# A change to a kernel

A Trainium2 kernel in Tile for eight cores. Each change is traced through the code before it is run; then its result is given, and at the end why.

## The inputs

From the reference program:

~~~python
D_MODEL = 1024
BATCH = 1
SEQ = 2048
DEPTH = 1
CHUNK = 64
POOL_WIDTH = D_MODEL // 2
POOL_WINDOWS = (2, 4, 8, 16)
N_POOL_GROUPS = len(POOL_WINDOWS)
POOL_GROUP = POOL_WIDTH // N_POOL_GROUPS
SB_WIDTH = D_MODEL - POOL_WIDTH
SB_HEAD_DIM = 64
SB_HEADS = SB_WIDTH // SB_HEAD_DIM
Q_BLOCK = 128
D_FF = 4 * D_MODEL
PLE_DIM = 256
IN_WIDTH = POOL_WIDTH + 3 * SB_WIDTH
EPS = 1e-6
kernel_name = "hybrid_pool_stickbreaking_block"
_drawn_inputs = setup_float32
def setup_float32(seed: int = 0) -> dict:
    key = jax.random.key(0)
    ks = jax.random.split(key, 20)
    f32 = jnp.float32
    def nrm(k, shape, fan_in):
        return jax.random.normal(k, shape, f32) * (fan_in ** -0.5)
    def gain(k, shape):
        return 1.0 + 0.05 * jax.random.normal(k, shape, f32)
    return {
        "x": jax.random.normal(ks[0], (BATCH, SEQ, D_MODEL), f32),
        "p": jax.random.normal(ks[1], (DEPTH, BATCH, SEQ, PLE_DIM), f32),
        "g_mix_pre": gain(ks[2], (DEPTH, D_MODEL)),
        "w_in": nrm(ks[3], (DEPTH, D_MODEL, IN_WIDTH), D_MODEL),
        "w_pool": nrm(ks[4], (DEPTH, N_POOL_GROUPS, POOL_GROUP, POOL_GROUP), POOL_GROUP),
        "pool_scale": gain(ks[5], (DEPTH, POOL_WIDTH)),
        "g_sb": gain(ks[6], (DEPTH, SB_WIDTH)),
        "w_out": nrm(ks[7], (DEPTH, D_MODEL, D_MODEL), D_MODEL),
        "g_mix_post": gain(ks[8], (DEPTH, D_MODEL)),
        "g_mlp_pre": gain(ks[9], (DEPTH, D_MODEL)),
        "w_up": nrm(ks[10], (DEPTH, D_MODEL, D_FF), D_MODEL),
        "w_down": nrm(ks[11], (DEPTH, D_FF, D_MODEL), D_FF),
        "g_mlp_post": gain(ks[12], (DEPTH, D_MODEL)),
        "w_ple_gate": nrm(ks[13], (DEPTH, D_MODEL, D_MODEL), D_MODEL),
        "w_ple_proj": nrm(ks[14], (DEPTH, PLE_DIM, D_MODEL), PLE_DIM),
        "g_ple": gain(ks[15], (DEPTH, D_MODEL)),
    }
def setup_float32(seed=0):
    import zlib
    import numpy as np
    out = dict(_drawn_inputs(seed))
    spreads = {}
    factors = {}
    for name, (base, spread) in spreads.items():
        noise = np.random.default_rng([zlib.crc32(name.encode()), seed]).standard_normal(out[name].shape)
        drawn = base * np.exp(spread * noise) if base else spread * noise
        out[name] = __import__('jax').numpy.asarray(drawn.astype(out[name].dtype))
    for name, factor in factors.items():
        out[name] = (out[name] * factor).astype(out[name].dtype)
    return out
def setup_inputs():
    return {k: jnp.asarray(v).astype(jnp.bfloat16) for k, v in setup_float32(0).items()}
~~~

## The kernel

This version passes the check below.

~~~python
import numpy as np
import ml_dtypes
import concourse.bass as bass
from concourse import mybir
BF = mybir.dt.bfloat16
F32 = mybir.dt.float32
AF = mybir.ActivationFunctionType
ALU = mybir.AluOpType
GROUPS = [list(range(8))]
EPS = 1e-6
WINDOWS = (2, 4, 8, 16)
def input_shard_spec():
    return {}
def _tables():
    stat = np.zeros((128, 256), np.float32)
    stat[:, :128] = np.eye(128)
    t = np.arange(128)
    stat[:, 128:] = np.where(t[None, :] < t[:, None], 0.0, -30000.0)
    i = np.arange(128)
    own = np.zeros((8, 128, 4, 128), np.float32)
    halo = np.zeros((8, 32, 2, 4, 128), np.float32)
    d = i[None, :] - i[:, None]
    hd = i[None, :] - (np.arange(16)[:, None] - 16)
    for r in range(8):
        for g, w in enumerate(WINDOWS):
            cnt = np.minimum(128 * r + i + 1, w)[None, :]
            own[r, :, g] = np.where((d >= 0) & (d < w), 1.0 / cnt, 0.0) - (d == 0)
            if r > 0:
                halo[r, :16, 0, g] = np.where(hd < w, 1.0 / w, 0.0)
            halo[r, 16:, 1, g] = np.where(hd < w, 1.0 / w, 0.0)
    bf = ml_dtypes.bfloat16
    return stat.astype(bf), own.reshape(8, 128, 512).astype(bf), halo.reshape(8, 32, 1024).astype(bf)
def kernel(tc, ins, outs):
    nc = tc.nc
    x, p, out = ins["x"], ins["p"], outs[0]
    stat_np, own_np, halo_np = _tables()
    stat_d = nc.inline_tensor(stat_np, name="stat_tab")
    own_d = nc.inline_tensor(own_np, name="own_tab")
    halo_d = nc.inline_tensor(halo_np, name="halo_tab")
    pid = nc.sync.partition_id()
    from contextlib import ExitStack
    with ExitStack() as st:
        cst = st.enter_context(tc.sbuf_pool(name="cst", bufs=1))
        wk = st.enter_context(tc.sbuf_pool(name="wk", bufs=1))
        big = st.enter_context(tc.sbuf_pool(name="big", bufs=1))
        ps = st.enter_context(tc.psum_pool(name="ps", bufs=1))
        SLOT = 8192
        def place(slot, shape, dt, name, byte=0, bufs=1):
            return big.tile(shape, dt, name=name, tag=name, bufs=bufs, offset=slot * SLOT + byte)
        def psum(shape, dt, tag):
            bufs = {"z": 2, "tr": 1, "o": 1, "acc0": 1, "acc1": 1, "mm": 2}[tag]
            return ps.tile(shape, dt, name=tag, tag=tag, bufs=bufs)
        SY = mybir.DependencyInfo(mybir.DependencyClass.Sync, mybir.DependencyReason.DATA)
        def behind(load, inst):
            tc.add_manual_dep(load.ins, inst.ins.name, SY, reason="keeps the DMA queues short for an exchange")
        mh = cst.tile([128, 8], F32, name="mh")
        zero = cst.tile([128, 1], F32, name="zero")
        nc.gpsimd.memset(zero[:], 0.0)
        nc.gpsimd.memset(mh[:], -0.5)
        warm = cst.tile([128, 1], F32, name="warm")
        nc.scalar.activation(warm[:], zero[:], AF.Sigmoid)
        xt = [cst.tile([128, 1024], BF, name=f"x{T}") for T in range(2)]
        xh = place(4, [32, 1024], BF, "xh", 6144)
        for T in range(2):
            nc.sync.dma_start(out=xt[T][:], in_=x[0, bass.ds(pid * 128 + 1024 * T, 128), :])
        stat = cst.tile([128, 256], BF, name="stat")
        nc.scalar.dma_start(out=stat[:], in_=stat_d[:, :])
        ident = stat[:, 0:128]
        dmask = stat[:, 128:256]
        grow = cst.tile([24, 128], BF, name="grow")
        nc.scalar.dma_start(out=grow[0:8, :], in_=ins["g_mix_pre"][0].rearrange("(k p) -> k p", p=128))
        nc.scalar.dma_start(out=grow[8:16, :], in_=ins["g_mlp_pre"][0].rearrange("(k p) -> k p", p=128))
        nc.scalar.dma_start(out=grow[16:20, :], in_=ins["g_sb"][0].rearrange("(k p) -> k p", p=128))
        nc.scalar.dma_start(out=grow[20:24, :], in_=ins["pool_scale"][0].rearrange("(k p) -> k p", p=128))
        w_in = ins["w_in"][0].rearrange("(k p) n -> p k n", p=128)
        w_up = ins["w_up"][0].rearrange("(k p) n -> p k n", p=128)
        w_dn = ins["w_down"][0].rearrange("(f j p) n -> f p j n", p=128, j=4)
        w_gt = ins["w_ple_gate"][0].rearrange("(k p) n -> p k n", p=128)
        win = []
        def load_win(lo, slot):
            w = place(slot, [128, 8, 512], BF, f"win{slot}")
            nc.sync.dma_start(out=w[:], in_=w_in[:, :, lo:lo + 512])
            win.append(w)
        load_win(512, 0)
        load_win(1024, 1)
        nc.sync.dma_start(out=xh[0:16, :], in_=x[0, bass.ds((pid * 128 + 2032) % 2048, 16), :])
        nc.sync.dma_start(out=xh[16:32, :], in_=x[0, bass.ds(pid * 128 + 1008, 16), :])
        load_win(1536, 2)
        load_win(0, 3)
        Mo = [place(7, [128, 512], BF, f"Mo{T}", 3072 + 1024 * T) for T in range(2)]
        Mh = place(7, [32, 2, 512], BF, "Mh", 5120)
        nc.sync.dma_start(out=Mo[0][:], in_=own_d[bass.ds(pid, 1), :, :].rearrange("o p c -> (o p) c"))
        nc.sync.dma_start(out=Mo[1][:], in_=own_d[1, :, :])
        nc.sync.dma_start(out=Mh[:].rearrange("p a b -> p (a b)"), in_=halo_d[bass.ds(pid, 1), :, :].rearrange("o p c -> (o p) c"))
        wpool = cst.tile([128, 4, 128], BF, name="wpool")
        nc.sync.dma_start(out=wpool[:], in_=ins["w_pool"][0].rearrange("g c d -> c g d"))
        pt = [place(4, [128, 256], BF, f"pt{T}", 4608 + 512 * T) for T in range(2)]
        for T in range(2):
            nc.sync.dma_start(out=pt[T][:], in_=p[0, 0, bass.ds(pid * 128 + 1024 * T, 128), :])
        wple = place(6, [128, 2, 1024], BF, "wple")
        nc.sync.dma_start(out=wple[:], in_=ins["w_ple_proj"][0].rearrange("(k p) n -> p k n", p=128))
        gbc = {}
        gbc["g_ple"] = place(6, [128, 1024], BF, "gple", 4096)
        for n in ("g_mix_post", "g_mlp_post"):
            gbc[n] = cst.tile([128, 1024], BF, name=n)
        def load_g(n, trig):
            behind(nc.sync.dma_start(out=gbc[n][:], in_=ins[n][0, :].partition_broadcast(128)), trig)
        wout = place(8, [128, 8, 1024], BF, "wout")
        def load_wout(trig):
            behind(nc.sync.dma_start(out=wout[:], in_=ins["w_out"][0].rearrange("(k p) n -> p k n", p=128)), trig)
        def load_up(fc, slot, nm="u", trig=None):
            w = place(slot, [128, 8, 512], BF, f"{nm}{fc}")
            d = nc.sync.dma_start(out=w[:], in_=w_up[:, :, fc * 512:(fc + 1) * 512])
            if trig is not None:
                behind(d, trig)
            return w
        def load_dn(fc, slot, nm="d", trig=None):
            w = place(slot, [128, 4, 1024], BF, f"{nm}{fc}")
            d = nc.sync.dma_start(out=w[:], in_=w_dn[fc])
            if trig is not None:
                behind(d, trig)
            return w
        def load_gt(n, slot, trig=None):
            w = place(slot, [128, 8, 512], BF, f"gt{n}")
            d = nc.sync.dma_start(out=w[:], in_=w_gt[:, :, n * 512:(n + 1) * 512])
            if trig is not None:
                behind(d, trig)
            return w
        rqk = [cst.tile([128, 8, 2, 128], BF, name=f"rqk{T}") for T in range(2)]
        rv = [cst.tile([128, 8, 64], BF, name=f"rv{T}") for T in range(2)]
        ro = [cst.tile([128, 8, 64], BF, name=f"ro{T}") for T in range(2)]
        def rsq(ms, w=1, scale2=None):
            rs = wk.tile([128, 8], F32, name="rs", tag="rs", bufs=6)[0:ms.shape[0], 0:w]
            nc.gpsimd.tensor_scalar(out=rs, in0=ms, scalar1=EPS, scalar2=None, op0=ALU.add)
            nc.gpsimd.tensor_tensor(out=rs, in0=rs, in1=mh[0:ms.shape[0], 0:w], op=ALU.pow)
            return rs
        def square(src, n, scale, ms):
            junk = wk.tile([128, 1024], BF, name="junk", tag="junk", bufs=1)
            nc.scalar.activation(junk[0:src.shape[0], 0:n], src, AF.Square, scale=scale, accum_out=ms)
        def msq():
            return wk.tile([128, 2], F32, name="ms", tag="ms", bufs=6)
        hnT = place(4, [128, 8, 288], BF, "hnT")
        hh = place(7, [128, 8, 32], BF, "hh", 7168)
        mqk = [place(5, [64, 8, 2, 128], BF, f"mqk{T}", 4096 * T) for T in range(2)]
        mv = [place(6, [128, 8, 64], BF, f"mv{T}", 6144 + 1024 * T) for T in range(2)]
        gT = cst.tile([128, 24], F32, name="gT")
        def norm(src, P):
            ms = msq()
            square(src, 1024, 1.0 / 32, ms[0:P, 0:1])
            rs = rsq(ms[0:P, 0:1])
            hn = wk.tile([128, 1024], BF, name="hn", tag="hn", bufs=2)
            nc.vector.tensor_scalar(out=hn[0:P, :], in0=src, scalar1=rs, scalar2=None, op0=ALU.mult)
            return hn
        def halo_T():
            dd["h"] = norm_T(hnH, 32, [], "mm")
        def halo_evac():
            nc.vector.tensor_tensor(out=hh[:], in0=dd["h"][:, :, 0:32], in1=gT[:, 0:8].unsqueeze(2).to_broadcast([128, 8, 32]), op=ALU.mult)
        def norm_T(hn, P, dst, tag="tr"):
            tp = psum([128, 8, 128], BF, tag)
            for k in range(8):
                nc.tensor.transpose(tp[:, k, 0:P], hn[0:P, k * 128:(k + 1) * 128], ident[0:P, 0:P])
            for (lo, n, d) in dst:
                nc.vector.tensor_tensor(out=d, in0=tp[:, :, lo:lo + n], in1=gT[:, 0:8].unsqueeze(2).to_broadcast([128, 8, n]), op=ALU.mult)
            return tp
        colA = (16, 160)
        def qk(T, c):
            c0 = colA[T]
            q4 = psum([128, 4, 128], F32, "mm")
            for h in range(4):
                for k in range(8):
                    nc.tensor.matmul(q4[:, h, :], lhsT=win[c][:, k, h * 128:(h + 1) * 128], rhs=hnT[:, k, c0:c0 + 128], start=(k == 0), stop=(k == 7))
            mv_ = mqk[T][:, :, c, :].rearrange("p (j g) t -> p g j t", g=2)
            nc.vector.tensor_copy(mv_[:, 0], q4[0:64])
            nc.scalar.copy(mv_[:, 1], q4[64:128])
        def vproj(T):
            c0 = colA[T]
            v = psum([128, 512], F32, "mm")
            for k in range(8):
                nc.tensor.matmul(v[:], lhsT=hnT[:, k, c0:c0 + 128], rhs=win[2][:, k, :], start=(k == 0), stop=(k == 7))
            nc.vector.tensor_copy(mv[T][:], v[:].rearrange("p (h c) -> p h c", h=8))
        om = [cst.tile([128, 8, 64], BF, name=f"om{T}") for T in range(2)]
        def send_qkv(cc, T, sem):
            i1 = cc.remote_dma_broadcast_einops(rqk[T][0:64].rearrange("p s c t -> p s (c t)"), mqk[T][:].rearrange("p s c t -> p s (c t)"), remote_sem=sem, rearrange="R p S f -> S p R f")
            i2 = cc.remote_dma_broadcast_einops(rv[T][:], mv[T][:], remote_sem=sem, rearrange="R p S f -> S p R f")
            cc.wait_inc(sem, i1 + i2, acquire=[rqk[T][:], rv[T][:]])
        def send_o(cc, T, sem):
            i2 = cc.remote_dma_broadcast_einops(ro[T][:], om[T][:], remote_sem=sem, rearrange="R p S f -> S p R f")
            cc.wait_inc(sem, i2, acquire=[ro[T][:]])
        class Piece:
            pass
        def attention(after):
            pieces = []
            for T in range(2):
                for r in range(8):
                    blk = Piece()
                    blk.R = blk.o = None
                    lst = [(T, r + 1)] + ([(0, 8)] if T else [])
                    for pi, (Tk, nb) in enumerate(lst):
                        q = Piece()
                        q.blk, q.T, q.r, q.Tk, q.nb = blk, T, r, Tk, nb
                        q.first, q.last = pi == 0, pi == len(lst) - 1
                        pieces.append(q)
            osm = [wk.tile([128, 8, 64], F32, name=f"os{T}", tag="os", bufs=1) for T in range(1)] * 2
            mso = [cst.tile([128, 8], F32, name=f"mso{T}") for T in range(2)]
            def Z(q):
                blk, n = q.blk, q.nb * 128
                R = q.R = wk.tile([128, 1025], F32, name="R", tag="R", bufs=4)
                if q.first:
                    nc.gpsimd.memset(R[:, n:n + 1], 1.0)
                for c0 in reversed(range(0, q.nb, 4)):
                    c1 = min(c0 + 4, q.nb)
                    z = psum([128, 512], F32, "z")
                    w = (c1 - c0) * 128
                    has = q.first and c1 == q.nb
                    nc.tensor.matmul(z[:, 0:w], lhsT=rqk[q.T][:, q.r, 0, :], rhs=rqk[q.Tk][:, c0:c1, 1, :], start=True, stop=not has)
                    if has:
                        nc.tensor.matmul(z[:, w - 128:w], lhsT=ident, rhs=dmask, start=False, stop=True)
                    nc.scalar.activation(R[:, c0 * 128:c0 * 128 + w], z[:, 0:w], AF.Sigmoid, scale=-0.125)
            def S(q):
                R, n = q.R, q.nb * 128
                if not q.first:
                    nc.vector.tensor_copy(R[:, n:n + 1], q.blk.R[:, 0:1])
                rv_ = R[:, 0:n][:, ::-1]
                nc.vector.tensor_tensor_scan(out=rv_, data0=rv_, data1=zero[:].to_broadcast([128, n]), initial=1.0 if q.first else R[:, n:n + 1], op0=ALU.mult, op1=ALU.add)
                q.blk.R = R
                q.a = wk.tile([128, 1024], BF, name="a", tag="a", bufs=4)
                nc.gpsimd.tensor_tensor(out=q.a[:, 0:n], in0=R[:, 1:n + 1], in1=R[:, 0:n], op=ALU.subtract)
            def TR(q):
                tp = psum([128, 8, 128], BF, "tr")
                for j in range(q.nb):
                    nc.tensor.transpose(tp[:, j, :], q.a[:, j * 128:(j + 1) * 128], ident)
                q.aT = wk.tile([128, 8, 128], BF, name="aT", tag="aT", bufs=2)
                nc.scalar.copy(q.aT[:, 0:q.nb, :], tp[:, 0:q.nb, :])
            ends = ({3: 0, 7: 4}, {3: 0, 6: 4, 7: 7})
            cur = {}
            def AV(q):
                T, r = q.T, q.r
                if q.first and (r == 0 or r - 1 in ends[T]):
                    cur["o"] = psum([128, 4, 64], F32, "o")
                    cur["lo"] = r
                o, lo = cur["o"], cur["lo"]
                for j in range(q.nb):
                    nc.tensor.matmul(o[:, r - lo, :], lhsT=q.aT[:, j, :], rhs=rv[q.Tk][:, j, :], start=q.first and j == 0, stop=q.last and j == q.nb - 1)
                q.o = o
            def batch(q):
                return q.last and q.r in ends[q.T]
            def N1(q):
                lo, hi = ends[q.T][q.r], q.r + 1
                nc.vector.tensor_copy(osm[q.T][:, lo:hi, :], q.o[:, 0:hi - lo, :])
            def N2(q):
                for r in range(ends[q.T][q.r], q.r + 1):
                    square(osm[q.T][:, r, :], 64, 0.125, mso[q.T][:, r:r + 1])
            def N3(q):
                lo, hi = ends[q.T][q.r], q.r + 1
                q.rs = rsq(mso[q.T][:, lo:hi], hi - lo)
            def N4(q):
                lo, hi = ends[q.T][q.r], q.r + 1
                nc.vector.tensor_tensor(out=om[q.T][:, lo:hi, :], in0=osm[q.T][:, lo:hi, :], in1=q.rs.unsqueeze(2).to_broadcast([128, hi - lo, 64]), op=ALU.mult)
                if q.r == 7:
                    after(q.T)
            steps, nA = [], None
            N, LA = len(pieces), 3
            def add(cost, f, i):
                if 0 <= i < N:
                    steps.append((cost * pieces[i].nb, lambda: f(pieces[i])))
            def late(f, i):
                if 0 <= i < N and batch(pieces[i]):
                    steps.append((0, lambda: f(pieces[i])))
            for j in range(LA):
                add(128, Z, j)
                add(0, S, j)
            for i in range(N + 2):
                add(128, Z, i + LA)
                late(N2, i - 2)
                add(128, TR, i)
                late(N3, i - 2)
                add(0, S, i + LA)
                late(N4, i - 2)
                if 0 <= i - 2 and pieces[i - 2].T == 0 and pieces[i - 2].r == 7:
                    nA = len(steps)
                add(64, AV, i - 1)
                late(N1, i - 1)
            return steps, nA
        ypT = cst.tile([128, 4, 256], BF, name="ypT")
        us = [place(7, [128, 512], BF, f"us{T}", 1024 * T) for T in range(2)] + [place(7, [32, 512], BF, "ush", 2048)]
        def u_proj(b):
            lo, n = ((16, 128), (160, 128), None)[b] or (0, 32)
            u = psum([128, 512], F32, "mm")
            for k in range(8):
                l = hnT[:, k, lo:lo + n] if b < 2 else hh[:, k, :]
                nc.tensor.matmul(u[0:n, :], lhsT=l, rhs=win[3][:, k, :], start=(k == 0), stop=(k == 7))
            dd["u", b] = u[0:n, :]
        def u_evac(b):
            nc.scalar.copy(us[b][:], dd["u", b])
        dd = {}
        def pool_win(T):
            d = psum([128, 4, 128], F32, "mm")
            for g in range(4):
                cs = slice(g * 128, (g + 1) * 128)
                nc.tensor.matmul(d[:, g, :], lhsT=us[T][:, cs], rhs=Mo[T][:, cs], start=True, stop=False)
                nc.tensor.matmul(d[:, g, :], lhsT=us[2][:, cs], rhs=Mh[:, T, cs], start=False, stop=True)
            dd["d", T] = d
        def pool_evac(T):
            d = dd["d", T]
            dd[T] = wk.tile([128, 4, 128], BF, name="dpool", tag="dpool", bufs=2)
            nc.vector.tensor_copy(dd[T][:], d[:])
        def pool_mm(T):
            y = psum([128, 4, 128], F32, "mm")
            for g in range(4):
                nc.tensor.matmul(y[:, g, :], lhsT=wpool[:, g, :], rhs=dd[T][:, g, :], start=True, stop=True)
            dd["y", T] = y
        def y_evac(T):
            y = dd["y", T]
            nc.vector.tensor_tensor(out=ypT[:, :, T * 128:(T + 1) * 128], in0=y[:], in1=gT[:, 20:24].unsqueeze(2).to_broadcast([128, 4, 128]), op=ALU.mult)
        H = (slice(0, 512), slice(512, 1024))
        e = [cst.tile([128, 1024], BF, name=f"e{T}") for T in range(2)]
        pTs = {}
        def ple_T(T):
            tp = psum([128, 2, 128], BF, "mm")
            for k in range(2):
                nc.tensor.transpose(tp[:, k, :], pt[T][:, k * 128:(k + 1) * 128], ident)
            dd["p", T] = tp
        def ple_T_evac(T):
            tp = dd["p", T]
            pT = place((4, 7)[T], [128, 2, 128], BF, f"pT{T}", (5632, 7680)[T])
            nc.vector.tensor_copy(pT[:], tp[:])
            pTs[T] = pT
        def ple_mm(T):
            pe = [psum([128, 512], F32, f"acc{n}") for n in range(2)]
            ms = msq()
            for n in range(2):
                for k in range(2):
                    nc.tensor.matmul(pe[n][:], lhsT=pTs[T][:, k, :], rhs=wple[:, k, H[n]], start=(k == 0), stop=(k == 1))
            dd["pe", T] = pe, ms
        def ple_sq(T):
            pe, ms = dd["pe", T]
            for n in range(2):
                square(pe[n][:], 512, 1.0 / 32, ms[:, n:n + 1])
        def ple_rs(T):
            pe, ms = dd["pe", T]
            nc.gpsimd.tensor_tensor(out=ms[:, 0:1], in0=ms[:, 0:1], in1=ms[:, 1:2], op=ALU.add)
            dd["prs", T] = rsq(ms[:, 0:1])
        def ple_e(T):
            pe, ms = dd["pe", T]
            rs = dd["prs", T]
            for n in range(2):
                nc.vector.scalar_tensor_tensor(out=e[T][:, H[n]], in0=pe[n][:], scalar=rs, in1=gbc["g_ple"][:, H[n]], op0=ALU.mult, op1=ALU.mult)
        ht = [cst.tile([128, 1024], F32, name=f"h{T}") for T in range(2)]
        srs = [cst.tile([128, 1], F32, name=f"srs{T}") for T in range(2)]
        state = [Piece(), Piece()]
        def resid(T, acc, ms, g, base, s=None):
            c = Piece()
            def r1():
                c.m1 = wk.tile([128, 1], F32, name="m1", tag="m1", bufs=4)
                nc.vector.tensor_scalar(out=c.m1[:], in0=ms[:, 1:2], scalar1=ms[:, 0:1], scalar2=1.0, op0=ALU.add, op1=ALU.mult)
                if s is not None:
                    nc.vector.tensor_scalar(out=c.m1[:], in0=c.m1[:], scalar1=s, scalar2=s, op0=ALU.mult, op1=ALU.mult)
                c.rs = rsq(c.m1[:])
            def r2():
                if s is not None:
                    rs2 = wk.tile([128, 1], F32, name="m1", tag="m1", bufs=4)
                    nc.vector.tensor_mul(rs2[:], c.rs, s)
                    c.rs = rs2[:]
                state[T].hb = wk.tile([128, 1024], BF, name="hn", tag="hn", bufs=2)
                for n in range(2):
                    tmp = wk.tile([128, 512], F32, name="tmp", tag="tmp", bufs=2)
                    nc.vector.scalar_tensor_tensor(out=tmp[:], in0=acc[n][:], scalar=c.rs, in1=gbc[g][:, H[n]], op0=ALU.mult, op1=ALU.mult)
                    nc.vector.tensor_add(ht[T][:, H[n]], tmp[:], base[:, H[n]])
            def r3():
                for n in range(2):
                    nc.scalar.copy(state[T].hb[:, H[n]], ht[T][:, H[n]])
            return r1, r2, r3
        def tpose(T, gcol=None):
            hb = state[T].hb
            hT = wk.tile([128, 8, 128], BF, name="h2T", tag="h2T", bufs=2)
            for n in range(2):
                tp = psum([128, 8, 128], BF, ("tr", "mm")[n])
                for k in range(4):
                    nc.tensor.transpose(tp[:, k, :], hb[:, (4 * n + k) * 128:(4 * n + k + 1) * 128], ident)
                ks = slice(4 * n, 4 * n + 4)
                if gcol is None:
                    if n == 0:
                        nc.scalar.copy(hT[:, ks, :], tp[:, 0:4, :])
                    else:
                        nc.vector.tensor_copy(hT[:, ks, :], tp[:, 0:4, :])
                else:
                    nc.vector.tensor_tensor(out=hT[:, ks, :], in0=tp[:, 0:4, :], in1=gT[:, gcol + 4 * n:gcol + 4 * n + 4].unsqueeze(2).to_broadcast([128, 4, 128]), op=ALU.mult)
            state[T].hT = hT
        def mix_steps(T):
            s = state[T]
            def ys():
                tp = s.tp = psum([128, 4, 128], BF, "mm")
                rof = ro[T][:].rearrange("p h c -> p (h c)")
                for k in range(4):
                    nc.tensor.transpose(tp[:, k, :], rof[:, k * 128:(k + 1) * 128], ident)
            def ys_evac():
                tp = s.tp
                s.ysT = wk.tile([128, 4, 128], BF, name="ysT", tag="ysT")
                nc.vector.tensor_tensor(out=s.ysT[:], in0=tp[:], in1=gT[:, 16:20].unsqueeze(2).to_broadcast([128, 4, 128]), op=ALU.mult)
            def half(n):
                if n == 0:
                    s.acc = [psum([128, 512], F32, (f"acc{n}", "z")[T]) for n in range(2)]
                    s.ms = msq()
                for k in range(8):
                    l = ypT[:, k, T * 128:(T + 1) * 128] if k < 4 else s.ysT[:, k - 4, :]
                    nc.tensor.matmul(s.acc[n][:], lhsT=l, rhs=wout[:, k, H[n]], start=(k == 0), stop=(k == 7))
                square(s.acc[n][:], 512, 1.0 / 32, s.ms[:, n:n + 1])
                if n == 1:
                    s.r = resid(T, s.acc, s.ms, "g_mix_post", xt[T])
            def scale():
                ms = msq()
                square(ht[T][:], 1024, 1.0 / 32, ms[:, 0:1])
                s.ms2 = ms
            def scale2():
                ms = s.ms2
                nc.gpsimd.tensor_scalar(out=srs[T][:], in0=ms[:, 0:1], scalar1=EPS, scalar2=None, op0=ALU.add)
                nc.gpsimd.tensor_tensor(out=srs[T][:], in0=srs[T][:], in1=mh[:, 1:2], op=ALU.pow)
            return [(512, ys), (800, None), (0, ys_evac), (4096, lambda: half(0)), (4096, lambda: half(1)), (1200, None), (0, lambda: s.r[0]()), (1200, None),
                    (0, lambda: s.r[1]()), (3500, None), (0, lambda: s.r[2]()), (2000, None), (0, scale), (3000, None), (0, scale2)]
        def mlp_steps(T, order, weights):
            s = state[T]
            steps = [(1024, lambda: tpose(T, 8))]
            ms_, ts_ = {}, {}
            def up(i, half):
                fc = order[i]
                wu = weights[fc][0]
                if half == 0:
                    ms_[i] = psum([128, 4, 128], F32, "mm")
                m = ms_[i]
                for j in (0, 1) if half == 0 else (2, 3):
                    for k in range(8):
                        nc.tensor.matmul(m[:, j, :], lhsT=wu[:, k, j * 128:(j + 1) * 128], rhs=s.hT[:, k, :], start=(k == 0), stop=(k == 7))
            def act(i):
                    m = ms_[i]
                    r_ = wk.tile([128, 4, 128], BF, name="relu", tag="relu", bufs=2)
                    nc.scalar.activation(r_[:], m[:], AF.Relu)
                    ts_[i] = wk.tile([128, 4, 128], BF, name="mT", tag="mT", bufs=3)
                    nc.vector.tensor_mul(ts_[i][:], r_[:], r_[:])
            def down(i, half):
                fc = order[i]
                wd = weights[fc][1]
                last = i == len(order) - 1
                if i == 0 and half == 0:
                    s.acc = [psum([128, 512], F32, f"acc{n}") for n in range(2)]
                    s.ms = msq()
                pairs = [(j, half) for j in range(4)] if last else [(j, n) for j in (2 * half, 2 * half + 1) for n in range(2)]
                for j, n in pairs:
                    nc.tensor.matmul(s.acc[n][:], lhsT=ts_[i][:, j, :], rhs=wd[:, j, H[n]], start=(i == 0 and j == 0), stop=(last and j == 3))
                if last:
                    square(s.acc[half][:], 512, 1.0 / 32, s.ms[:, half:half + 1])
                    if half == 1:
                        s.r = resid(T, s.acc, s.ms, "g_mlp_post", ht[T], s=srs[T][:])
            n = len(order)
            for i in range(n + 1):
                for half in range(2):
                    if i < n:
                        steps.append((2048, lambda i=i, half=half: up(i, half)))
                if i < n:
                    steps.append((0, lambda i=i: act(i)))
                for half in range(2):
                    if i >= 1:
                        steps.append((2048, lambda i=i, half=half: down(i - 1, half)))
            steps += [(1200, None), (0, lambda: s.r[0]()), (1200, None), (0, lambda: s.r[1]()), (3500, None), (0, lambda: s.r[2]())]
            return steps
        ob = [[cst.tile([128, 512], BF, name=f"ob0{n}") for n in range(2)], [place(12 + n, [128, 512], BF, f"ob1{n}") for n in range(2)]]
        def gate_steps(T, wg, after):
            s = state[T]
            def g_(n):
                g = psum([128, 512], F32, "mm")
                for k in range(8):
                    nc.tensor.matmul(g[:], lhsT=s.hT[:, k, :], rhs=wg[n][:, k, :], start=(k == 0), stop=(k == 7))
                gs = wk.tile([128, 512], BF, name="gs", tag="gs", bufs=2)
                nc.scalar.activation(gs[:], g[:], AF.Sigmoid)
                nc.vector.tensor_mul(gs[:], gs[:], e[T][:, H[n]])
                nc.vector.tensor_add(ob[T][n][:], gs[:], ht[T][:, H[n]])
                after(n)
            return [(1024, lambda: tpose(T)), (4096, lambda: g_(0)), (4096, lambda: g_(1))]
        def merge(*tracks):
            items = []
            for ti, (steps, lo, hi) in enumerate(tracks):
                tot = sum(c for c, _ in steps) or 1
                acc = 0
                for i, (c, f) in enumerate(steps):
                    items.append((lo + (hi - lo) * acc / tot, ti, i, f))
                    acc += c
            items.sort(key=lambda t: t[:3])
            for it in items:
                if it[3] is not None:
                    it[3]()
        E_ = mybir.EngineType
        st.enter_context(tc.manual_schedule(engines={E_.PE, E_.Activation, E_.DVE, E_.Pool, E_.SP}))
        hnA = norm(xt[0][:], 128)
        hnB = norm(xt[1][:], 128)
        for T in range(2):
            nc.gpsimd.memset(rqk[T][64:128, :, :, :], 0.0)
        gp = psum([128, 24], BF, "tr")
        nc.tensor.transpose(gp[:], grow[:], ident[0:24, 0:24])
        nc.vector.tensor_copy(gT[:], gp[:])
        norm_T(hnA, 128, [(0, 128, hnT[:, :, 16:144])])
        cm = tc.collective(replica_groups=GROUPS, sems=2, shared_outs=[rqk[0][:], rqk[1][:], rv[0][:], rv[1][:]])
        cc1 = cm.__enter__()
        qk(0, 0)
        norm_T(hnB, 128, [(0, 128, hnT[:, :, 160:288])])
        qk(0, 1)
        qk(1, 0)
        vproj(0)
        send_qkv(cc1, 0, cc1.sems[0])
        trig = cc1.last_trigger
        load_g("g_ple", trig)
        qk(1, 1)
        hnH = norm(xh[:], 32)
        vproj(1)
        send_qkv(cc1, 1, cc1.sems[1])
        trig = cc1.last_trigger
        cm.__exit__(None, None, None)
        load_g("g_mix_post", trig)
        load_g("g_mlp_post", trig)
        load_wout(trig)
        W = {}
        W[0] = (load_up(0, 10), load_dn(0, 11))
        W[1] = (load_up(1, 12), load_dn(1, 13))
        box = {}
        def open_e2():
            box["cm"] = tc.collective(replica_groups=GROUPS, sems=2, shared_outs=[ro[0][:], ro[1][:]])
            box["cc"] = box["cm"].__enter__()
        def e2(T):
            cc = box["cc"]
            send_o(cc, T, cc.sems[T])
            trig = cc.last_trigger
            if T == 0:
                W[2] = (load_up(2, 0, trig=trig), load_dn(2, 1))
                W[3] = (load_up(3, 2), load_dn(3, 3))
                W[4] = (load_up(4, 4), load_dn(4, 5))
                W[5] = (load_up(5, 6), load_dn(5, 7))
            else:
                box["trig"] = trig
                box["cm"].__exit__(None, None, None)
        steps, nA = attention(e2)
        G = (400, None)
        L = lambda f, *a: (0, lambda: f(*a))
        P = lambda c, f, *a: (c, lambda: f(*a))
        fill = [P(4096, u_proj, 0), P(512, halo_T), L(u_evac, 0), P(4096, u_proj, 1), L(halo_evac), P(512, ple_T, 0), G, L(u_evac, 1), P(4096, u_proj, 2), L(ple_T_evac, 0), P(512, ple_T, 1), G, L(u_evac, 2),
                P(2048, ple_mm, 0), L(ple_T_evac, 1), G, P(1024, pool_win, 0), L(ple_sq, 0), G, P(1024, pool_win, 1), L(pool_evac, 0), L(ple_rs, 0), G, L(pool_evac, 1), P(512, pool_mm, 0), L(ple_e, 0), P(512, pool_mm, 1), G,
                P(2048, ple_mm, 1), L(y_evac, 0), L(ple_sq, 1), G, L(y_evac, 1), L(ple_rs, 1), G, G, L(ple_e, 1)]
        merge((steps[:nA], 0, 1), (fill, 0, 0.9), ([(0, open_e2)], 0.7, 0.7))
        def late(k):
            if k == "u6":
                W[6] = (load_up(6, 10), load_dn(6, 11))
            elif k == "u7":
                W[7] = (load_up(7, 12), load_dn(7, 13))
        m_ = mlp_steps(0, list(range(8)), W)
        m_.insert(1 + 3 + 5, (0, lambda: late("u6")))
        m_.insert(1 + 3 + 5 + 1 + 5, (0, lambda: late("u7")))
        tailA = mix_steps(0)
        tailB = mix_steps(1)
        merge((steps[nA:], 0, 1), (tailA, 0.12, 0.27), (m_, 0.27, 1.28), (tailB, 1.1, 1.28))
        wg = [load_gt(n, n, trig=box["trig"]) for n in range(2)]
        gA = gate_steps(0, wg, lambda n: None)
        WB = dict(W)
        WB[0] = (load_up(0, 8, "ru"), load_dn(0, 9, "rd"))
        mB = mlp_steps(1, [7, 6, 5, 4, 3, 0, 1, 2], WB)
        def run(lst):
            for c, f in lst:
                if f is not None:
                    f()
        cut = 1 + 3 + 5
        run(mB[:1 + 3 + 3])
        run(gA)
        run(mB[1 + 3 + 3:cut])
        WB[1] = (load_up(1, 12, "ru"), load_dn(1, 13, "rd"))
        run(mB[cut:cut + 5])
        WB[2] = (load_up(2, 10, "ru"), load_dn(2, 11, "rd"))
        run(mB[cut + 5:cut + 20])
        gat = [[place(4, [128, 8, 512], BF, "gatA0"), place(5, [128, 8, 512], BF, "gatA1")], [place(6, [128, 8, 512], BF, "gatB0"), place(7, [128, 8, 512], BF, "gatB1")]]
        def send_out(cc, T, n, sem):
            i2 = cc.remote_dma_broadcast_einops(gat[T][n][:], ob[T][n][:], remote_sem=sem, repeat="R p f -> S p R f")
            cc.wait_inc(sem, i2, acquire=[gat[T][n][:]])
            nc.sync.dma_start(out=out[0, T * 1024:(T + 1) * 1024, H[n]].rearrange("(r p) c -> p r c", p=128), in_=gat[T][n][:])
        with tc.collective(replica_groups=GROUPS, sems=4, shared_outs=[gat[T][n][:] for T in range(2) for n in range(2)]) as cc:
            for n in range(2):
                send_out(cc, 0, n, cc.sems[n])
            run(mB[cut + 20:])
            run(gate_steps(1, wg, lambda n: send_out(cc, 1, n, cc.sems[2 + n])))
~~~

## The check

Each version is built for the chip and then run in the instruction-level simulator with its race detector on. The run must end, and the outputs must be finite and agree with the reference within bounds. A version can fail by a data race, a semaphore race, a deadlock, NaN or inf, wrong values, a read of memory that it has not written, or a refusal by the build. The simulator fills memory that was never written with NaN and refuses most reads of bytes that still belong to an earlier tile. Tile gives a tile its slot at its first write; tiles of one tag take their slots in the order in which the code first writes them, while other ready work may be reordered; a deadlock over slots is found when the kernel is built.

## Change 1, to the kernel above

~~~diff
--- before.py
+++ after.py
@@ -89,25 +89,34 @@
         load_win(0, 3)
         Mo = [place(7, [128, 512], BF, f"Mo{T}", 3072 + 1024 * T) for T in range(2)]
         Mh = place(7, [32, 2, 512], BF, "Mh", 5120)
-        nc.sync.dma_start(out=Mo[0][:], in_=own_d[bass.ds(pid, 1), :, :].rearrange("o p c -> (o p) c"))
-        nc.sync.dma_start(out=Mo[1][:], in_=own_d[1, :, :])
-        nc.sync.dma_start(out=Mh[:].rearrange("p a b -> p (a b)"), in_=halo_d[bass.ds(pid, 1), :, :].rearrange("o p c -> (o p) c"))
         wpool = cst.tile([128, 4, 128], BF, name="wpool")
-        nc.sync.dma_start(out=wpool[:], in_=ins["w_pool"][0].rearrange("g c d -> c g d"))
         pt = [place(4, [128, 256], BF, f"pt{T}", 4608 + 512 * T) for T in range(2)]
-        for T in range(2):
-            nc.sync.dma_start(out=pt[T][:], in_=p[0, 0, bass.ds(pid * 128 + 1024 * T, 128), :])
         wple = place(6, [128, 2, 1024], BF, "wple")
-        nc.sync.dma_start(out=wple[:], in_=ins["w_ple_proj"][0].rearrange("(k p) n -> p k n", p=128))
         gbc = {}
         gbc["g_ple"] = place(6, [128, 1024], BF, "gple", 4096)
         for n in ("g_mix_post", "g_mlp_post"):
             gbc[n] = cst.tile([128, 1024], BF, name=n)
+        wout = place(8, [128, 8, 1024], BF, "wout")
+        w_ot = ins["w_out"][0].rearrange("(k p) n -> p k n", p=128)
+        def load(trig, out_, in_):
+            d = nc.sync.dma_start(out=out_, in_=in_)
+            if trig is not None:
+                behind(d, trig)
+        def load_pool(trig):
+            load(trig, Mo[0][:], own_d[bass.ds(pid, 1), :, :].rearrange("o p c -> (o p) c"))
+            load(None, Mo[1][:], own_d[1, :, :])
+            load(None, Mh[:].rearrange("p a b -> p (a b)"), halo_d[bass.ds(pid, 1), :, :].rearrange("o p c -> (o p) c"))
+            load(None, wpool[:], ins["w_pool"][0].rearrange("g c d -> c g d"))
+        def load_ple(trig):
+            for T in range(2):
+                load(trig, pt[T][:], p[0, 0, bass.ds(pid * 128 + 1024 * T, 128), :])
+            load(trig, wple[:], ins["w_ple_proj"][0].rearrange("(k p) n -> p k n", p=128))
+            load_g("g_ple", trig)
         def load_g(n, trig):
-            behind(nc.sync.dma_start(out=gbc[n][:], in_=ins[n][0, :].partition_broadcast(128)), trig)
-        wout = place(8, [128, 8, 1024], BF, "wout")
-        def load_wout(trig):
-            behind(nc.sync.dma_start(out=wout[:], in_=ins["w_out"][0].rearrange("(k p) n -> p k n", p=128)), trig)
+            load(trig, gbc[n][:], ins[n][0, :].partition_broadcast(128))
+        def load_wout(h, trig):
+            ks = slice(4 * h, 4 * h + 4)
+            load(trig, wout[:, ks, :], w_ot[:, ks, :])
         def load_up(fc, slot, nm="u", trig=None):
             w = place(slot, [128, 8, 512], BF, f"{nm}{fc}")
             d = nc.sync.dma_start(out=w[:], in_=w_up[:, :, fc * 512:(fc + 1) * 512])
@@ -163,12 +172,16 @@
                 nc.vector.tensor_tensor(out=d, in0=tp[:, :, lo:lo + n], in1=gT[:, 0:8].unsqueeze(2).to_broadcast([128, 8, n]), op=ALU.mult)
             return tp
         colA = (16, 160)
+        dd = {}
         def qk(T, c):
             c0 = colA[T]
             q4 = psum([128, 4, 128], F32, "mm")
             for h in range(4):
                 for k in range(8):
                     nc.tensor.matmul(q4[:, h, :], lhsT=win[c][:, k, h * 128:(h + 1) * 128], rhs=hnT[:, k, c0:c0 + 128], start=(k == 0), stop=(k == 7))
+            dd["qk", T, c] = q4
+        def qk_evac(T, c):
+            q4 = dd["qk", T, c]
             mv_ = mqk[T][:, :, c, :].rearrange("p (j g) t -> p g j t", g=2)
             nc.vector.tensor_copy(mv_[:, 0], q4[0:64])
             nc.scalar.copy(mv_[:, 1], q4[64:128])
@@ -177,12 +190,17 @@
             v = psum([128, 512], F32, "mm")
             for k in range(8):
                 nc.tensor.matmul(v[:], lhsT=hnT[:, k, c0:c0 + 128], rhs=win[2][:, k, :], start=(k == 0), stop=(k == 7))
+            dd["v", T] = v
+        def v_evac(T):
+            v = dd["v", T]
             nc.vector.tensor_copy(mv[T][:], v[:].rearrange("p (h c) -> p h c", h=8))
         om = [cst.tile([128, 8, 64], BF, name=f"om{T}") for T in range(2)]
-        def send_qkv(cc, T, sem):
+        def send_qk(cc, T, sem):
             i1 = cc.remote_dma_broadcast_einops(rqk[T][0:64].rearrange("p s c t -> p s (c t)"), mqk[T][:].rearrange("p s c t -> p s (c t)"), remote_sem=sem, rearrange="R p S f -> S p R f")
+            cc.wait_inc(sem, i1, acquire=[rqk[T][:]])
+        def send_v(cc, T, sem):
             i2 = cc.remote_dma_broadcast_einops(rv[T][:], mv[T][:], remote_sem=sem, rearrange="R p S f -> S p R f")
-            cc.wait_inc(sem, i1 + i2, acquire=[rqk[T][:], rv[T][:]])
+            cc.wait_inc(sem, i2, acquire=[rv[T][:]])
         def send_o(cc, T, sem):
             i2 = cc.remote_dma_broadcast_einops(ro[T][:], om[T][:], remote_sem=sem, rearrange="R p S f -> S p R f")
             cc.wait_inc(sem, i2, acquire=[ro[T][:]])
@@ -191,7 +209,7 @@
         def attention(after):
             pieces = []
             for T in range(2):
-                for r in range(8):
+                for r in reversed(range(8)):
                     blk = Piece()
                     blk.R = blk.o = None
                     lst = [(T, r + 1)] + ([(0, 8)] if T else [])
@@ -231,13 +249,13 @@
                     nc.tensor.transpose(tp[:, j, :], q.a[:, j * 128:(j + 1) * 128], ident)
                 q.aT = wk.tile([128, 8, 128], BF, name="aT", tag="aT", bufs=2)
                 nc.scalar.copy(q.aT[:, 0:q.nb, :], tp[:, 0:q.nb, :])
-            ends = ({3: 0, 7: 4}, {3: 0, 6: 4, 7: 7})
+            ends = ({4: 8, 1: 4, 0: 1}, {4: 8, 1: 4, 0: 1})
             cur = {}
             def AV(q):
                 T, r = q.T, q.r
-                if q.first and (r == 0 or r - 1 in ends[T]):
+                if q.first and (r == 7 or r + 1 in ends[T]):
                     cur["o"] = psum([128, 4, 64], F32, "o")
-                    cur["lo"] = r
+                    cur["lo"] = max(lo for lo in ends[T] if lo <= r)
                 o, lo = cur["o"], cur["lo"]
                 for j in range(q.nb):
                     nc.tensor.matmul(o[:, r - lo, :], lhsT=q.aT[:, j, :], rhs=rv[q.Tk][:, j, :], start=q.first and j == 0, stop=q.last and j == q.nb - 1)
@@ -245,18 +263,18 @@
             def batch(q):
                 return q.last and q.r in ends[q.T]
             def N1(q):
-                lo, hi = ends[q.T][q.r], q.r + 1
+                lo, hi = q.r, ends[q.T][q.r]
                 nc.vector.tensor_copy(osm[q.T][:, lo:hi, :], q.o[:, 0:hi - lo, :])
             def N2(q):
-                for r in range(ends[q.T][q.r], q.r + 1):
+                for r in range(q.r, ends[q.T][q.r]):
                     square(osm[q.T][:, r, :], 64, 0.125, mso[q.T][:, r:r + 1])
             def N3(q):
-                lo, hi = ends[q.T][q.r], q.r + 1
+                lo, hi = q.r, ends[q.T][q.r]
                 q.rs = rsq(mso[q.T][:, lo:hi], hi - lo)
             def N4(q):
-                lo, hi = ends[q.T][q.r], q.r + 1
+                lo, hi = q.r, ends[q.T][q.r]
                 nc.vector.tensor_tensor(out=om[q.T][:, lo:hi, :], in0=osm[q.T][:, lo:hi, :], in1=q.rs.unsqueeze(2).to_broadcast([128, hi - lo, 64]), op=ALU.mult)
-                if q.r == 7:
+                if q.r == 0:
                     after(q.T)
             steps, nA = [], None
             N, LA = len(pieces), 3
@@ -276,7 +294,7 @@
                 late(N3, i - 2)
                 add(0, S, i + LA)
                 late(N4, i - 2)
-                if 0 <= i - 2 and pieces[i - 2].T == 0 and pieces[i - 2].r == 7:
+                if 0 <= i - 2 and pieces[i - 2].T == 0 and pieces[i - 2].r == 0:
                     nA = len(steps)
                 add(64, AV, i - 1)
                 late(N1, i - 1)
@@ -292,7 +310,6 @@
             dd["u", b] = u[0:n, :]
         def u_evac(b):
             nc.scalar.copy(us[b][:], dd["u", b])
-        dd = {}
         def pool_win(T):
             d = psum([128, 4, 128], F32, "mm")
             for g in range(4):
@@ -497,29 +514,33 @@
         nc.tensor.transpose(gp[:], grow[:], ident[0:24, 0:24])
         nc.vector.tensor_copy(gT[:], gp[:])
         norm_T(hnA, 128, [(0, 128, hnT[:, :, 16:144])])
-        cm = tc.collective(replica_groups=GROUPS, sems=2, shared_outs=[rqk[0][:], rqk[1][:], rv[0][:], rv[1][:]])
+        cm = tc.collective(replica_groups=GROUPS, sems=4, shared_outs=[rqk[0][:], rqk[1][:], rv[0][:], rv[1][:]])
         cc1 = cm.__enter__()
         qk(0, 0)
+        qk_evac(0, 0)
         norm_T(hnB, 128, [(0, 128, hnT[:, :, 160:288])])
         qk(0, 1)
-        qk(1, 0)
+        qk_evac(0, 1)
+        send_qk(cc1, 0, cc1.sems[0])
+        hnH = norm(xh[:], 32)
         vproj(0)
-        send_qkv(cc1, 0, cc1.sems[0])
-        trig = cc1.last_trigger
-        load_g("g_ple", trig)
-        qk(1, 1)
-        hnH = norm(xh[:], 32)
-        vproj(1)
-        send_qkv(cc1, 1, cc1.sems[1])
-        trig = cc1.last_trigger
-        cm.__exit__(None, None, None)
-        load_g("g_mix_post", trig)
-        load_g("g_mlp_post", trig)
-        load_wout(trig)
+        v_evac(0)
+        send_v(cc1, 0, cc1.sems[1])
+        load_pool(cc1.last_trigger)
+        load_g("g_mix_post", None)
+        load_g("g_mlp_post", None)
+        load_wout(0, None)
         W = {}
-        W[0] = (load_up(0, 10), load_dn(0, 11))
-        W[1] = (load_up(1, 12), load_dn(1, 13))
         box = {}
+        def e1b(which):
+            if which == 0:
+                send_qk(cc1, 1, cc1.sems[2])
+            else:
+                send_v(cc1, 1, cc1.sems[3])
+                trig = cc1.last_trigger
+                cm.__exit__(None, None, None)
+                load_wout(1, trig)
+                W[0] = (load_up(0, 10), None)
         def open_e2():
             box["cm"] = tc.collective(replica_groups=GROUPS, sems=2, shared_outs=[ro[0][:], ro[1][:]])
             box["cc"] = box["cm"].__enter__()
@@ -528,10 +549,11 @@
             send_o(cc, T, cc.sems[T])
             trig = cc.last_trigger
             if T == 0:
-                W[2] = (load_up(2, 0, trig=trig), load_dn(2, 1))
+                W[0] = (W[0][0], load_dn(0, 11, trig=trig))
+                W[1] = (load_up(1, 12), load_dn(1, 13))
+                load_ple(None)
+                W[2] = (load_up(2, 0), load_dn(2, 1))
                 W[3] = (load_up(3, 2), load_dn(3, 3))
-                W[4] = (load_up(4, 4), load_dn(4, 5))
-                W[5] = (load_up(5, 6), load_dn(5, 7))
             else:
                 box["trig"] = trig
                 box["cm"].__exit__(None, None, None)
@@ -539,10 +561,9 @@
         G = (400, None)
         L = lambda f, *a: (0, lambda: f(*a))
         P = lambda c, f, *a: (c, lambda: f(*a))
-        fill = [P(4096, u_proj, 0), P(512, halo_T), L(u_evac, 0), P(4096, u_proj, 1), L(halo_evac), P(512, ple_T, 0), G, L(u_evac, 1), P(4096, u_proj, 2), L(ple_T_evac, 0), P(512, ple_T, 1), G, L(u_evac, 2),
-                P(2048, ple_mm, 0), L(ple_T_evac, 1), G, P(1024, pool_win, 0), L(ple_sq, 0), G, P(1024, pool_win, 1), L(pool_evac, 0), L(ple_rs, 0), G, L(pool_evac, 1), P(512, pool_mm, 0), L(ple_e, 0), P(512, pool_mm, 1), G,
-                P(2048, ple_mm, 1), L(y_evac, 0), L(ple_sq, 1), G, L(y_evac, 1), L(ple_rs, 1), G, G, L(ple_e, 1)]
-        merge((steps[:nA], 0, 1), (fill, 0, 0.9), ([(0, open_e2)], 0.7, 0.7))
+        fill = [P(4096, qk, 1, 0), L(qk_evac, 1, 0), P(4096, qk, 1, 1), L(qk_evac, 1, 1), G, L(e1b, 0), P(4096, vproj, 1), L(v_evac, 1), G, L(e1b, 1), P(512, halo_T), P(4096, u_proj, 0), L(halo_evac), P(4096, u_proj, 1), L(u_evac, 0), P(4096, u_proj, 2), L(u_evac, 1), G, L(u_evac, 2),
+                P(1024, pool_win, 0), G, P(1024, pool_win, 1), L(pool_evac, 0), G, L(pool_evac, 1), P(512, pool_mm, 0), P(512, pool_mm, 1), L(y_evac, 0), G, L(y_evac, 1)]
+        merge((steps[:nA], 0, 1), (fill, -0.05, 1.0), ([(0, open_e2)], 0.75, 0.75))
         def late(k):
             if k == "u6":
                 W[6] = (load_up(6, 10), load_dn(6, 11))
@@ -553,7 +574,14 @@
         m_.insert(1 + 3 + 5 + 1 + 5, (0, lambda: late("u7")))
         tailA = mix_steps(0)
         tailB = mix_steps(1)
-        merge((steps[nA:], 0, 1), (tailA, 0.12, 0.27), (m_, 0.27, 1.28), (tailB, 1.1, 1.28))
+        PT = [P(512, ple_T, 0), P(512, ple_T, 1), G, L(ple_T_evac, 0), L(ple_T_evac, 1), G, P(2048, ple_mm, 0), G, L(ple_sq, 0), G, L(ple_rs, 0), G, G, L(ple_e, 0), P(2048, ple_mm, 1), G, L(ple_sq, 1), G, L(ple_rs, 1), G, G, L(ple_e, 1)]
+        def load5():
+            W[4] = (load_up(4, 4), load_dn(4, 5))
+            W[5] = (load_up(5, 6), load_dn(5, 7))
+        PT.append((0, load5))
+        chainA = m_[-6:]
+        m_ = m_[:-6]
+        merge((steps[nA:], 0, 1), (tailA, 0.08, 0.27), (PT, 0.2, 0.32), (m_, 0.25, 1.25), (tailB, 1.05, 1.22))
         wg = [load_gt(n, n, trig=box["trig"]) for n in range(2)]
         gA = gate_steps(0, wg, lambda n: None)
         WB = dict(W)
@@ -563,14 +591,12 @@
             for c, f in lst:
                 if f is not None:
                     f()
-        cut = 1 + 3 + 5
-        run(mB[:1 + 3 + 3])
-        run(gA)
-        run(mB[1 + 3 + 3:cut])
+        r1, r2, r3 = chainA[1], chainA[3], chainA[5]
+        run([mB[0], r1, mB[1], r2, mB[2], mB[3], mB[4], r3, mB[5], mB[6], gA[0], mB[7], gA[1], mB[8]])
         WB[1] = (load_up(1, 12, "ru"), load_dn(1, 13, "rd"))
-        run(mB[cut:cut + 5])
+        run([mB[9], gA[2]] + mB[10:14])
         WB[2] = (load_up(2, 10, "ru"), load_dn(2, 11, "rd"))
-        run(mB[cut + 5:cut + 20])
+        run(mB[14:29])
         gat = [[place(4, [128, 8, 512], BF, "gatA0"), place(5, [128, 8, 512], BF, "gatA1")], [place(6, [128, 8, 512], BF, "gatB0"), place(7, [128, 8, 512], BF, "gatB1")]]
         def send_out(cc, T, n, sem):
             i2 = cc.remote_dma_broadcast_einops(gat[T][n][:], ob[T][n][:], remote_sem=sem, repeat="R p f -> S p R f")
@@ -579,5 +605,5 @@
         with tc.collective(replica_groups=GROUPS, sems=4, shared_outs=[gat[T][n][:] for T in range(2) for n in range(2)]) as cc:
             for n in range(2):
                 send_out(cc, 0, n, cc.sems[n])
-            run(mB[cut + 20:])
+            run(mB[29:])
             run(gate_steps(1, wg, lambda n: send_out(cc, 1, n, cc.sems[2 + n])))
~~~

### Trace

1. The diff, in its order.
- Loads: `Mo`, `Mh`, `wpool`, `pt`, `wple` and `g_ple` move from the head of the SP stream into `load_pool` and `load_ple`. `wout` is loaded in halves `ks = slice(4*h, 4*h+4)`.
- `qk` and `vproj` lose their evacuations to `qk_evac` and `v_evac` (tag `mm`, through `dd`, now created earlier). `send_qkv` splits in two, with four semaphores.
- Attention walks r from 7 to 0, with new `ends`, `lo` (tag `o`, `os`, `mso`, `om`).
- The T=1 projections and sends move into `fill`; `e1b` exits the first collective there.
- `e2(0)` loads d0, u1, d1, ple, W[2], W[3]; `load5` loads W[4], W[5].
- ple work becomes track `PT`; the last six steps of `m_` become `chainA`; the mB and gA lists are interleaved.

2. Do the moved loads reach their tiles before the readers? `Mo`, `Mh` and `wpool` are written by `load_pool(cc1.last_trigger)`, before `merge`; `pool_win` is in `fill`. `pt`, `wple` and `gple` are written in `load_ple(None)` inside `e2(0)`; every ple step is in the second merge. Slot 4 holds hnT 0..4608, pt 4608..5632, pT0 5632..6144, xh 6144..8192. Slot 7 holds us 0..3072, Mo to 5120, Mh to 7168, hh to 7680, pT1 to 8192. Nothing overlaps. Both halves of `wout`, k 0..3 and 4..7, are traced before `tailA`. `load_g` is called inside `load_ple` only after its definition.

3. Semaphores: `sems[0]` and `sems[1]` serve T=0 qk and v, `sems[2]` and `sems[3]` serve T=1. Each has one send and one `wait_inc` with that send's own count, and no other send of the first collective uses it. `Z` reads rqk, covered by `acquire=[rqk[T][:]]`; `AV` reads rv, covered by its own acquire. Rows 64..127 of rqk are zeroed before the collective opens. Reading an acquired output while its collective is open also happens with `ro[0]`, which `tailA` reads before `e2(1)` exits; the exit's own code is not printed.

4. Is T=1's exchange traced before its readers? Costs of `steps[:nA]`: the three leading Z give 1024+896+768=2688; i=0..4 add 1664, 1920, 1600, 1280, 960, so Z(8) stands at 10112. Then 1664, 1472, 1152, 2112, 1792 give 18304, so Z(8) is at 0.552. The fill total is 30464. `e1b(0)` stands after 8592, at -0.05+1.05·0.282=0.246; `e1b(1)` after 12992, at 0.398. AV(8), the first reader of rv[1], is beyond nA. `open_e2` at 0.75 comes after the exit at 0.398, so the two collectives do not nest.

5. The reversed batches. At r=7 `cur["lo"]` is the largest key not above 7, which is 4; indices r-lo run 3,2,1,0, and N1 at r=4 copies osm[4:8] from o[0:4]. At r=3, r+1=4 is in `ends`, a new `o`, lo=1, indices 2,1,0; N1 at r=1 copies 1:4. At r=0, 1 is in `ends`, lo=0; N1 copies 0:1. Every row of `om` is written, then `q.r == 0` sends.
   One bank holds several groups, but each r's group closes before the next starts. The Trainium skill's PSUM page says the start flag clears bits and not data, so finished columns survive. For T=1 both pieces of one r are adjacent, with start on the first and stop on the last.

6. Rotation of `o`, `R`, `a`: N1(7) is traced at i=8 after AV(7), and AV(8) takes `o` at i=9. R has four buffers; Z(i+3) reuses R(i-1), whose last readers are its subtract and S(i)'s copy `q.blk.R[:, 0:1]`, both traced earlier. `a(i+3)` is written after TR(i-1). The shared `os` tile is overwritten by T=1's first batch long after N4 of T=0.

7. Tag `mm`, two buffers, in `fill`: qk(1,0), evac, qk(1,1), evac, vproj, evac; then halo and u0 live, `halo_evac` before u1, `u_evac 0` before u2, both remaining evacuations before `pool_win 0`. d0 and d1 are evacuated before the two y tiles. A third tile never precedes the reader that frees its slot, so no cycle forms. `y_evac(1)` may tie with `e2(0)` at 1.0, but they share no bytes.

8. The second merge. `tailA` totals 20404 over 0.08..0.27: r2 at 0.191, r3 at 0.223, scale at 0.242. Does `tpose(0, 8)` at 0.25 precede its `hb`? It does not; r3 fills it at 0.223. srs[0] comes at 0.27 and is first read in `chainA`.
   acc0/acc1 pass from tailA (last read 0.191) to ple_mm(0) at 0.224, ple_mm(1) at 0.277 just after `ple_e(0)`, last read 0.32, then to `down(0,0)` at 0.25+9216/66560=0.388. The order holds. The two `ple_T` tiles in `mm` are traced at 0.2 and 0.207, evacuated at 0.219, before `tpose`.

9. Weights. `load5` at 0.32 overwrites slots 4..7. Their readers, those of hnT, xh, pt, pT, mqk, mv, wple, gple, us, Mo, Mh and hh, are all traced before it, `ple_e(1)` included by list order. up(4), the first reader of W[4], stands near 0.7. W[0]'s down half is filled in `e2(0)`, before `m_` starts. u6 at 0.45 overwrites slots 10 and 11 after down(0), inserted before the six removed steps, so `m_[-6:]` still holds exactly the chain: indices 1, 3, 5 are r1, r2, r3.

10. The tail. The order is mB[0], r1, mB[1], r2, up to mB[6], gA[0], mB[7]. r2 reads A's acc before mB[7], which first writes B's acc0/acc1. gA[0] reads the hb that r3 filled. `h2T` for the gate takes the slot of A's MLP, whose reads have ended. g_(1) between mB[9] and mB[10] takes the `mm` bank that g_(0)'s Sigmoid frees, beside the half-filled up(2). WB[1] on slots 12 and 13 follows mB[8], the last reader of fc 7; WB[2] on 10 and 11 follows mB[13], the last reader of fc 6. The range 14:29 ends where cut+20 did, so `gat` opens at the same point, after fc 5 and fc 4 are read.

11. Neighbours: SP's waiting loads depend only on earlier-traced work, so the SP order gives no cycle. `behind` names triggers already issued. No new operand reaches Pool from PSUM, and the DVE and ACT reads of one `q4` bank are accesses that Tile orders.

12. No fault was found. The riskiest new access is Z(8)'s read of rqk[1], closed by `cc.wait_inc(sem, i1, acquire=[rqk[T][:]])` at 0.246 against 0.552. What remains open is the unprinted behaviour of the collective's exit amid attention. The forecast is a pass.

Verdict before the run: it passes the check (chance of passing: 88 in 100).

### Result

The version passed the check.

## Why change 1 passed

A near version deadlocked:

~~~text
concourse.bass_interp.DeadlockException: Deadlock detected!
Tile pT0_928 (needed by I-929, InstTensorCopy from kernel.py::343) is waiting for a slot of tag 'pT0' (without tag= or offset=, a tile's tag is its name) of pool 'big' (bufs=1); live tiles on the bytes of that tag's free slots: u4_800.
Tile u5_1057 (needed by I-1058, InstDMACopy from kernel.py::122) is waiting for a slot of tag 'u5' (without tag= or offset=, a tile's tag is its name) of pool 'big' (bufs=1); live tiles on the bytes of that tag's free slots: gple_143, wple_142.
If tiles on the same bytes must be live at the same time, give one of them other bytes, for example with offset= or a larger ring window.
[cut]
~~~

From that version to this one:

~~~diff
--- before.py
+++ after.py
@@ -555,5 +555,4 @@
                 W[2] = (load_up(2, 0), load_dn(2, 1))
                 W[3] = (load_up(3, 2), load_dn(3, 3))
-                W[4] = (load_up(4, 4), load_dn(4, 5))
             else:
                 box["trig"] = trig
@@ -578,4 +577,5 @@
         PT = [P(512, ple_T, 0), P(512, ple_T, 1), G, L(ple_T_evac, 0), L(ple_T_evac, 1), G, P(2048, ple_mm, 0), G, L(ple_sq, 0), G, L(ple_rs, 0), G, G, L(ple_e, 0), P(2048, ple_mm, 1), G, L(ple_sq, 1), G, L(ple_rs, 1), G, G, L(ple_e, 1)]
         def load5():
+            W[4] = (load_up(4, 4), load_dn(4, 5))
             W[5] = (load_up(5, 6), load_dn(5, 7))
         PT.append((0, load5))
~~~

The easiest place to break is slot 4. `pT0` lies at byte 5632 of that slot, and `u4` fills all 8192 bytes of it. The change moves the ple steps out of the first merge, where they ran before `e2(0)`, into `PT` in the second merge. The old place of `load_up(4, 4)`, inside `e2(0)`, therefore became wrong.

The near version kept it there. Its message says that `pT0_928` waits while `u4_800` is live on its bytes. `u4` had taken the slot once `pt`, `hnT` and `xh` were released and before `ple_T_evac` first wrote `pT0`. It is released only after `up(4)`, which PE reaches after `ple_mm(0)`, and `ple_mm(0)` needs `pT0`. `u5` waits on `gple_143` and `wple_142`, whose readers stand behind the same steps.

Here `PT.append((0, load5))` puts `u4` and `d4` after `ple_e(1)`, so `pT0` is written and read first. The rule comes from the message and the stated slot rule: a tile owns its bytes from its first write. Of two overlapping tiles placed by offset, the one whose first write comes first in program order goes first, and the later one waits for its last use.

In the earlier kernel `load_up(4, 4)` also stood in `e2(0)`. There the order of `fill` before `e2(0)` protected it.

On a chip. No chip run of this version is shown, and a pass in the simulator leaves that open.

The trace in hindsight. The forecast was right. Step 9 decided it: the readers of slots 4 to 7, pT and wple included, are traced before `load5`.

Step 4 is false in "after 12992": 8592+4096+400 is 13088. "The fill total is 30464" should be 30560, which puts the sends at 0.245 and 0.400, not "0.246" and "0.398". Step 12 repeats "0.246". Step 8 is false in "ple_mm(1) at 0.277": 5472 of 9120 gives 0.272. Step 1 is false where it counts `g_ple` among the loads at the head of the SP stream: the earlier kernel issues it with `load_g("g_ple", trig)`, after T=0's `send_qkv`. No conclusion changes.

Step 12 ranks Z(8) as riskiest; the near run shows that `u4` against `pT0` was tighter. The pass settles the doubt about the collective's exit amid attention for this simulator run. Steps 3 and 12 leave unprinted exit code open.

To carry over. When work is moved later past a load that reuses its bytes through `offset=`, check that every tile on those bytes, small derived ones such as `pT0` included, is first written before the load's place in the trace, unless nothing up to the loaded tile's last reader needs it or work queued behind its first write, and that no read of an earlier-written tile waits for the load or for work queued behind it.
